# A change to a kernel

A Trainium2 kernel in Tile. Each change is traced through the code before it is run; then its result is given, and at the end why.

## The inputs

From the reference program:

~~~python
D_MODEL = 1024
BATCH = 1
SEQ = 256
DEPTH = 1
DEC_BATCH = 1
DEC_SEQ = 512
PAST_LEN = 128
HEAD_DIM = 64
N_HEADS_A = D_MODEL // (2 * HEAD_DIM)
N_HEADS_B = D_MODEL // (2 * HEAD_DIM)
N_KV_B = 2
GQA_GROUP = N_HEADS_B // N_KV_B
WIDTH_A = N_HEADS_A * HEAD_DIM
WIDTH_B = N_HEADS_B * HEAD_DIM
MIX_WIDTH = WIDTH_A + WIDTH_B
KV_WIDTH_B = N_KV_B * HEAD_DIM
IN_COLS = 3 * WIDTH_A + WIDTH_B + 2 * KV_WIDTH_B
DILATED_BRANCHES = ((128, 1), (512, 4), (2048, 16))
WINDOW_B = 128
BLOCK_B = 128
ROPE_THETA = 500000.0
ROPE_DIM = HEAD_DIM // 4
D_FF = 4 * D_MODEL
EPS = 1e-6
NEG_BIG = -1e30
kernel_name = "hymba_dilated_swa_encoder"
_drawn_inputs = setup_inputs
def setup_inputs(seed: int = 0) -> dict:
    key = jax.random.key(seed)
    ks = jax.random.split(key, 16)
    f32 = jnp.float32
    def gain(k, n):
        return 1.0 + 0.01 * jax.random.normal(k, (DEPTH, n), f32)
    return {
        "x_prompt": jax.random.normal(ks[0], (BATCH, SEQ, D_MODEL), f32),
        "x_sample": jax.random.normal(ks[1], (DEC_BATCH, DEC_SEQ, D_MODEL), f32),
        "norm_attn": gain(ks[2], D_MODEL),
        "w_in": jax.random.normal(ks[3], (DEPTH, D_MODEL, IN_COLS), f32) * D_MODEL ** -0.5,
        "q_norm_a": gain(ks[4], HEAD_DIM),
        "k_norm_a": gain(ks[5], HEAD_DIM),
        "q_norm_b": gain(ks[6], HEAD_DIM),
        "k_norm_b": gain(ks[7], HEAD_DIM),
        "sink_b": 0.5 * jax.random.normal(ks[8], (DEPTH, N_HEADS_B), f32),
        "out_norm_a": gain(ks[9], WIDTH_A),
        "out_norm_b": gain(ks[10], WIDTH_B),
        "w_o": jax.random.normal(ks[11], (DEPTH, MIX_WIDTH, D_MODEL), f32) * MIX_WIDTH ** -0.5,
        "norm_mlp": gain(ks[12], D_MODEL),
        "w_up": jax.random.normal(ks[13], (DEPTH, D_MODEL, D_FF), f32) * D_MODEL ** -0.5,
        "w_down": jax.random.normal(ks[14], (DEPTH, D_FF, D_MODEL), f32) * D_FF ** -0.5,
    }
def setup_inputs(seed=0):
    import zlib
    import numpy as np
    out = dict(_drawn_inputs(seed))
    spreads = {}
    factors = {'norm_attn': 4.259,
     'q_norm_a': 8.0,
     'k_norm_a': 8.0,
     'q_norm_b': 8.0,
     'k_norm_b': 8.0,
     'sink_b': 8.0,
     'out_norm_a': 8.0,
     'out_norm_b': 8.0,
     'norm_mlp': 7.547}
    for name, (base, spread) in spreads.items():
        noise = np.random.default_rng([zlib.crc32(name.encode()), seed]).standard_normal(out[name].shape)
        drawn = base * np.exp(spread * noise) if base else spread * noise
        out[name] = __import__('jax').numpy.asarray(drawn.astype(out[name].dtype))
    for name, factor in factors.items():
        out[name] = (out[name] * factor).astype(out[name].dtype)
    return out
~~~

## The kernel

This version passes the check below. Lines that stand in the diff are not repeated here, as marked.

~~~python
from contextlib import ExitStack
import concourse.bass as bass
import concourse.tile as tile
from concourse import mybir
from concourse._compat import with_exitstack
from concourse.masks import make_identity
F32 = mybir.dt.float32
F32R = mybir.dt.float32r
AF = mybir.ActivationFunctionType
ALU = mybir.AluOpType
AX = mybir.AxisListType
P = 128
D = 1024
HD = 64
NF = 32
FC = 4
EPS = 1e-6
# ... lines 18 to 24 stand in the diff
    sb = ctx.enter_context(tc.tile_pool(name="sb", bufs=1))
    ps = ctx.enter_context(tc.tile_pool(name="ps", bufs=1, space=bass.MemoryType.PSUM))
    def heap(shape, dt, name):
        return sb.tile(shape, dt, tag="heap", name=name, bufs=NHEAP)
    def acc(name):
        return ps.tile([P, 512], F32, tag="acc", name=name, bufs=4)
    def att(name):
        return ps.tile([P, 512], F32, tag="att", name=name, bufs=4)
    ident = sb.tile([P, P], F32, name="ident")
    make_identity(nc, ident)
# ... lines 35 to 47 stand in the diff
    def load_w(src, shape, name):
        with tc.high_priority(offset=600):
            raw = sb.tile(shape, F32, tag="raw", name=name + "r", bufs=3)
            hi = sb.tile(shape, F32R, tag="whi", name=name + "h", bufs=NW)
            lo = sb.tile(shape, F32R, tag="wlo", name=name + "l", bufs=NW)
# ... lines 53 to 68 stand in the diff
        nc.tensor.matmul(out, xh, wl, start=False, stop=False)
        nc.tensor.matmul(out, xl, wh, start=False, stop=stop)
    junk_n = [0]
    def junk(w=512):
# ... lines 73 to 79 stand in the diff
    def load_x(b):
        b.xT = []
        per = 1024 // b.n
        for u in range(8 // per):
# ... lines 84 to 123 stand in the diff
        sq = junk()[:, :w]
        nc.scalar.activation(sq, pt[:, :w], AF.Square, scale=rxt)
        sm = sb.tile([P, 3, 8], F32, tag="sm3", name=name + "s", bufs=4)
        nc.vector.reduce_sum(sm[:, 0, :nh], sq.rearrange("p (h d) -> p h d", d=HD), axis=AX.X)
        rsqrt_mean(sm[:, 2, :nh], sm[:, 0, :nh], HD, sm[:, 1, :nh])
        nc.gpsimd.tensor_scalar(sm[:, 0, :nh], sm[:, 2, :nh], rxt, None, op0=ALU.mult)
        qn = sb.tile([P, 8, HD], F32, tag="t2", name=name, bufs=NT2)
        nc.vector.tensor_mul(qn[:, :nh], pt[:, :w].rearrange("p (h d) -> p h d", d=HD),
                             sm[:, 0, :nh, None].to_broadcast([P, nh, HD]))
        return qn
    def rope(t, qn, parts, name):
        tmp = sb.tile([P, 2, 8, 16], F32, tag="rp", name=name, bufs=2)
        for h0, nh, g in parts:
            hs = slice(h0, h0 + nh)
            for i, tab in ((0, T1), (1, T2)):
                nc.gpsimd.tensor_tensor(tmp[:, i, hs], qn[:, hs, 0:16],
                                        tab[:, t, g, None, :].to_broadcast([P, nh, 16]), op=ALU.mult)
        h0, h1 = parts[0][0], parts[-1][0] + parts[-1][1]
        hs = slice(h0, h1)
        nc.gpsimd.tensor_sub(qn[:, hs, 0:8], tmp[:, 0, hs, 0:8], tmp[:, 1, hs, 8:16])
        nc.gpsimd.tensor_add(qn[:, hs, 8:16], tmp[:, 0, hs, 8:16], tmp[:, 1, hs, 0:8])
    def to_T(qn, npair, name):
        pt = att(name)
        for i in range(npair):
            nc.tensor.transpose(pt[:, i * P:(i + 1) * P],
                                qn[:, 2 * i:2 * i + 2].rearrange("p h d -> p (h d)"), ident)
        return pt
    def gained(hi, lo, src, g):
        nc.scalar.activation(hi, src, AF.Copy, scale=gv[:, g:g + 1])
        nc.vector.scalar_tensor_tensor(lo, src, gv[:, g:g + 1], hi.bitcast(F32),
                                       op0=ALU.mult, op1=ALU.subtract)
    def hilo(b, name):
        if b is P_:
            t = heap([P, 2, 2, b.n], F32R, name)
            return t[:, 0], t[:, 1]
        return [heap([P, 2, b.n], F32R, name + x) for x in "hl"]
    def evac_qkA(b, half):
        q = hilo(b, f"qA{b.nm}{half}")
        k = hilo(b, f"kA{b.nm}{half}")
# ... lines 163 to 282 stand in the diff
        if grp == 1:
            e = sb.tile([P, 4, 8], F32, tag="sink", name=f"e{b.nm}", bufs=1)
            nc.vector.tensor_sub(e[:, :b.nt], NM[:, ts, hs],
                                 nsink[:, None, :].to_broadcast([P, b.nt, 8]))
            nc.scalar.activation(e[:, :b.nt], e[:, :b.nt], AF.Exp)
            nc.vector.tensor_add(LS[:, ts, hs], LS[:, ts, hs], e[:, :b.nt])
        nc.vector.reciprocal(LS[:, ts, hs], LS[:, ts, hs])
        sm = sb.tile([P, 3, 4], F32, tag="smo", name=f"smo{b.nm}{grp}", bufs=2)
        for t in range(b.nt):
            o = b.o[grp][:, t]
            o3 = o.rearrange("p (h d) -> p h d", d=HD)
            nc.vector.tensor_mul(o3, o3, LS[:, b.t0 + t, hs, None].to_broadcast([P, 8, HD]))
            nc.scalar.activation(junk(), o, AF.Square, accum_out=sm[:, 0, t:t + 1])
# ... lines 296 to 308 stand in the diff
            h = sb.tile([P, b.nt, 512], F32, tag="o" + b.nm, name=f"h{b.nm}{n}", bufs=2)
            nc.sync.dma_start(
# ... lines 311 to 323 stand in the diff
        per = 1024 // b.n
        b.hn = [[heap([P, per, b.n], F32R, f"hn{b.nm}{u}{x}") for x in "hl"] for u in range(8 // per)]
        sm = sb.tile([P, 4, 4], F32, tag="smh", name=f"smh{b.nm}", bufs=2)
        for t in range(b.nt):
            for n in range(2):
# ... lines 329 to 383 stand in the diff
            hi = heap([P, D], F32R, f"wd{f}h")
            lo = heap([P, D], F32R, f"wd{f}l")
# ... lines 386 to 397 stand in the diff
    T1 = sb.tile([P, 4, 4, 16], F32, name="T1")
    T2 = sb.tile([P, 4, 4, 16], F32, name="T2")
    MA = sb.tile([P, 896], F32, name="MA")
    MB = sb.tile([P, 384], F32, name="MB")
    nsink = sb.tile([P, 8], F32, name="nsink")
    NM = sb.tile([P, 6, 16], F32, name="NM")
# ... lines 404 to 461 stand in the diff
    f = np.float32
    c = np.ascontiguousarray
    xs, xp = np.asarray(x_sample)[0], np.asarray(x_prompt)[0]
    w = np.asarray(w_in)[0]
    ar = {"x": np.concatenate([xs, xp], 0)}
    ar["xTs"] = c(xs.T.reshape(4, 2, P, 512).transpose(0, 2, 1, 3))
    ar["xTp"] = c(xp.T.reshape(2, 4, P, 256).transpose(0, 2, 1, 3))
    qa, ka, va = w[:, 0:512], w[:, 512:1024], w[:, 1024:1536]
    qb, kb, vb = w[:, 1536:2048], w[:, 2048:2176], w[:, 2176:2304]
    qb = qb.reshape(D, 2, 4, HD).transpose(0, 2, 1, 3).reshape(D, 512)
    cols = [np.concatenate([qa[:, :256], ka[:, :256]], 1), va,
            np.concatenate([qa[:, 256:], ka[:, 256:]], 1), qb]
    for i, m in enumerate(cols):
        ar[f"w_in{i}"] = c(m.reshape(4, 2, P, 512).transpose(0, 2, 1, 3))
    ar["w_in4"] = c(np.concatenate([kb, vb], 1).reshape(2, 4, P, 256).transpose(0, 2, 1, 3))
    ar["w_o"] = c(np.asarray(w_o)[0].reshape(4, 2, P, 2, 512).transpose(3, 0, 2, 1, 4))
    ar["w_up"] = c(np.asarray(w_up)[0].reshape(8, P, NF, P).transpose(2, 1, 0, 3))
    ar["w_down"] = c(np.asarray(w_down)[0])
    ar["gat"] = c(np.asarray(norm_attn)[0].reshape(8, P).T)
    ar["gqk"] = np.stack([np.asarray(g)[0] for g in (q_norm_a, k_norm_a, q_norm_b, k_norm_b)])
    ar["go"] = np.concatenate([np.asarray(out_norm_a)[0], np.asarray(out_norm_b)[0]])[None]
    ar["gm"] = np.asarray(norm_mlp)
    ar["sink"] = np.asarray(sink_b)
    inv = f(500000.0) ** (-np.arange(8, dtype=f) * f(2.0) / f(16))
    ang = np.arange(512, dtype=f)[:, None] * inv[None, :]
    cs = np.stack([np.cos(ang), np.sin(ang)]).astype(f)
    ar["rope"] = c(np.concatenate([cs, cs], -1).reshape(2, 4, P, 16).transpose(2, 0, 1, 3))
    d = np.arange(896)[None, :] - 384 - np.arange(P)[:, None]
    ad = np.abs(d)
    n = (ad <= 64) + 1 * ((d % 4 == 0) & (ad <= 256)) + 1 * (d % 16 == 0)
    ar["mA"] = np.where(n > 0, -np.log(np.maximum(n, 1)), BIG).astype(f)
    d = np.arange(384)[None, :] - P - np.arange(P)[:, None]
    ar["mB"] = np.where(np.abs(d) <= 128, 0.0, BIG).astype(f)
    return ar
def kernel(**inputs):
    import numpy as np
    import concourse.bacc as bacc
    from concourse.bass_utils import run_bass_kernel_spmd
    nc = bacc.Bacc("TRN2", target_bir_lowering=False, num_devices=1)
    arrays = _layouts(**inputs)
    aps = {n: nc.dram_tensor(n, v.shape, mybir.dt.from_np(v.dtype), kind="ExternalInput").ap()
           for n, v in arrays.items()}
    for n, s in (("yp", 256), ("ys", 512)):
        aps[n] = nc.dram_tensor(n, (s, D), F32, kind="ExternalOutput").ap()
    with tile.TileContext(nc) as tc:
        tile_encoder(tc, aps)
    r = run_bass_kernel_spmd(nc, [arrays], core_ids=[0])
    return tuple(r.results[0][n][None] for n in ("yp", "ys"))
~~~

## The check

Each version is built for the chip and then run in the instruction-level simulator with its race detector on. The run must end, and the outputs must be finite and agree with the reference within bounds. A version can fail by a data race, a semaphore race, a deadlock, NaN or inf, wrong values, a read of memory that it has not written, or a refusal by the build. The simulator fills memory that was never written with NaN and refuses most reads of bytes that still belong to an earlier tile. Tile gives a tile its slot at its first write; tiles of one tag take their slots in the order in which the code first writes them, while other ready work may be reordered; a deadlock over slots is found when the kernel is built.

## Change 1, to the kernel above

~~~diff
--- before.py
+++ after.py
@@ -18,7 +18,11 @@
 BIG = 1e30
 NHEAP = 28
 NW = 3
-NT2 = 8
+NPR = 4
+LAT = 8.0
+MM, TR = 0.216, 0.109
+RATIO = 1.4, 1.4, 0.65, 1.1
+NT2 = 4
 @with_exitstack
 def tile_encoder(ctx: ExitStack, tc: tile.TileContext, a):
     nc = tc.nc
@@ -35,13 +39,43 @@
     mhalf = sb.tile([P, 8], F32, name="mhalf")
     nc.gpsimd.memset(mhalf, -0.5)
     rx = sb.tile([P, 6], F32, name="rx")
-    sx = sb.tile([P, 6], F32, name="sx")
+    ones = sb.tile([P, 1], F32, name="ones")
+    nc.gpsimd.memset(ones, 1.0)
     gat = sb.tile([P, 8], F32, name="gat")
     nc.sync.dma_start(gat, a["gat"])
     def rsqrt_mean(out, ss, n, tmp):
         w = ss.shape[-1]
         nc.vector.tensor_scalar(tmp, ss, 1.0 / n, EPS, op0=ALU.mult, op1=ALU.add)
         nc.gpsimd.tensor_tensor(out, tmp, mhalf[:, :w], op=ALU.pow)
+    clk = [0.0]
+    later = []
+    def tick(c):
+        clk[0] += c
+        while later and later[0][0] <= clk[0]:
+            later.pop(0)[1]()
+    def defer(dt, f):
+        later.append((clk[0] + dt, f))
+    def flush():
+        while later:
+            later.pop(0)[1]()
+    def run(s):
+        for c in s:
+            tick(c)
+    def pace(main, fill, ratio):
+        f = 0.0
+        for c in main:
+            tick(c)
+            f += c * ratio
+            while f > 0:
+                d = next(fill, 0)
+                if not d:
+                    break
+                tick(d)
+                f -= d
+    def until(fill, done):
+        while not done():
+            c = next(fill)
+            tick(c if c else 1.0)
     def split(raw, hi, lo):
         nc.scalar.activation(hi, raw, AF.Copy)
         nc.vector.tensor_sub(lo, raw, hi.bitcast(F32))
@@ -53,16 +87,25 @@
             nc.sync.dma_start(raw, src)
             split(raw, hi, lo)
         return hi, lo
-    def load_xT(src, k0, nk, n, name):
+    def load_xT(b, u, nk, n):
+        name = f"xT{b.nm}{u}"
         raw = sb.tile([P, nk, n], F32, tag="raw", name=name + "r", bufs=3)
         hi = heap([P, nk, n], F32R, name + "h")
         lo = heap([P, nk, n], F32R, name + "l")
-        nc.sync.dma_start(raw, src)
+        nc.sync.dma_start(raw, a["xT" + b.nm][u])
         for j in range(nk):
-            g = gat[:, k0 + j:k0 + j + 1]
+            k = u * nk + j
+            g = gat[:, k:k + 1]
             nc.scalar.activation(hi[:, j], raw[:, j], AF.Copy, scale=g)
             nc.vector.scalar_tensor_tensor(lo[:, j], raw[:, j], g, hi[:, j].bitcast(F32),
                                            op0=ALU.mult, op1=ALU.subtract)
+        if u == 0:
+            b.xq = heap([P, nk, n], F32, name + "q")
+            nc.scalar.activation(b.xq, raw, AF.Square)
+        else:
+            sq = heap([P, nk, n], F32, name + "q")
+            nc.scalar.activation(sq, raw, AF.Square)
+            nc.gpsimd.tensor_add(b.xq, b.xq, sq)
         return hi, lo
     def mm3(out, xh, xl, wh, wl, start, stop):
         nc.tensor.matmul(out, xh, wh, start=start, stop=False)
@@ -73,7 +116,8 @@
         junk_n[0] += 1
         return sb.tile([P, w], F32, tag="t2", name=f"junk{junk_n[0]}", bufs=NT2)
     class Batch:
-        pass
+        def __init__(self):
+            self.done = set()
     S_, P_ = Batch(), Batch()
     S_.n, S_.t0, S_.nt, S_.nm = 512, 0, 4, "s"
     P_.n, P_.t0, P_.nt, P_.nm = 256, 4, 2, "p"
@@ -84,40 +128,48 @@
             b.xT.append(None)
     def xT_unit(b, u):
         per = 1024 // b.n
-        src = a["xT" + b.nm][u]
-        b.xT[u] = load_xT(src, u * per, per, b.n, f"xT{b.nm}{u}")
+        b.xT[u] = load_xT(b, u, per, b.n)
     def xT_slice(b, k, t):
         per = 1024 // b.n
         h, l = b.xT[k // per]
         j = k % per
         return h[:, j, t * P:(t + 1) * P], l[:, j, t * P:(t + 1) * P]
     def x_stats(b):
+        per = 1024 // b.n
+        pt = att(f"xs{b.nm}")
         for t in range(b.nt):
-            raw = sb.tile([P, D], F32, tag="raw", name=f"xn{b.nm}{t}", bufs=3)
-            nc.sync.dma_start(raw, a["x"][(b.t0 + t) * P:(b.t0 + t + 1) * P, :])
-            nc.scalar.activation(raw, raw, AF.Square, accum_out=sx[:, b.t0 + t:b.t0 + t + 1])
-        s = slice(b.t0, b.t0 + b.nt)
-        tmp = sb.tile([P, 6], F32, tag="sm", name=f"rxt{b.nm}", bufs=4)
-        rsqrt_mean(rx[:, s], sx[:, s], D, tmp[:, :b.nt])
+            for j in range(per):
+                nc.tensor.matmul(pt[:, t:t + 1], b.xq[:, j, t * P:(t + 1) * P], ones,
+                                 start=(t == 0 and j == 0), stop=(t == b.nt - 1 and j == per - 1),
+                                 skip_group_check=True)
+        tmp = sb.tile([P, 4], F32, tag="sm", name=f"rxt{b.nm}", bufs=2)
+        nc.vector.tensor_scalar(tmp[:, :b.nt], pt[:, :b.nt], 1.0 / D, EPS, op0=ALU.mult, op1=ALU.add)
+        nc.gpsimd.tensor_tensor(rx[:, b.t0:b.t0 + b.nt], tmp[:, :b.nt], mhalf[:, :b.nt], op=ALU.pow)
     def project(b, c, width, evac, first=False):
         nk = 1024 // width
-        pts = [acc(f"pj{b.nm}{c}_{t}") for t in range(b.nt)]
+        per = 1024 // b.n
+        pts = None
         for u in range(8 // nk):
             if first:
-                per = 1024 // b.n
                 for v in range(u * nk // per, ((u + 1) * nk - 1) // per + 1):
                     if b.xT[v] is None:
                         xT_unit(b, v)
             wh, wl = load_w(a[f"w_in{c}"][u], [P, nk, width], f"wi{b.nm}{c}_{u}")
-            if first and u == 3:
-                x_stats(b)
+            if pts is None:
+                pts = [acc(f"pj{b.nm}{c}_{t}") for t in range(b.nt)]
             for t in range(b.nt):
                 for j in range(nk):
                     k = u * nk + j
                     xh, xl = xT_slice(b, k, t)
                     mm3(pts[t][:, :width], xh, xl, wh[:, j], wl[:, j], k == 0, k == 7)
+                yield 3 * nk * MM * width / 512
+        if first:
+            x_stats(b)
         for t in range(b.nt):
-            evac(t, pts[t])
+            f = evac(t, pts[t])
+            if f:
+                defer(LAT + 2 * t, f)
+        b.done.add(c)
     def head_norm(b, t, pt, nh, name):
         rxt = rx[:, b.t0 + t:b.t0 + t + 1]
         w = nh * HD
@@ -163,120 +215,183 @@
         def evac(t, pt):
             qn = head_norm(b, t, pt, 8, f"qn{b.nm}{half}_{t}")
             rope(t, qn, ((0, 4, 0), (4, 4, 1)), f"rp{b.nm}{half}_{t}")
-            pT = to_T(qn, 4, f"qT{b.nm}{half}_{t}").rearrange("p (i n) -> p i n", i=4)
-            ts = slice(t * P, (t + 1) * P)
-            gained(q[0][:, :, ts], q[1][:, :, ts], pT[:, 0:2], 0)
-            gained(k[0][:, :, ts], k[1][:, :, ts], pT[:, 2:4], 1)
+            def rest():
+                pT = to_T(qn, 4, f"qT{b.nm}{half}_{t}").rearrange("p (i n) -> p i n", i=4)
+                ts = slice(t * P, (t + 1) * P)
+                gained(q[0][:, :, ts], q[1][:, :, ts], pT[:, 0:2], 0)
+                gained(k[0][:, :, ts], k[1][:, :, ts], pT[:, 2:4], 1)
+            return rest
         return q, k, evac
-    def evac_v(b, name, nh, tag):
+    def v_split(b, t, pt, vt):
+        rxt = rx[:, b.t0 + t:b.t0 + t + 1]
+        src = pt.rearrange("p (h d) -> p h d", d=HD)
+        nc.scalar.activation(vt[:, :, 0], src, AF.Copy, scale=rxt)
+        nc.vector.scalar_tensor_tensor(vt[:, :, 1], src, rxt, vt[:, :, 0].bitcast(F32),
+                                       op0=ALU.mult, op1=ALU.subtract)
+    def evac_v(b):
         v = []
         def evac(t, pt):
-            rxt = rx[:, b.t0 + t:b.t0 + t + 1]
-            if tag is None:
-                vt = heap([P, nh, 2, HD], F32R, f"{name}{t}")
-            else:
-                vt = sb.tile([P, nh, 2, HD], F32R, tag=tag, name=f"{name}{t}", bufs=4)
-            v.append(vt)
-            src = pt.rearrange("p (h d) -> p h d", d=HD)
-            nc.scalar.activation(vt[:, :, 0], src, AF.Copy, scale=rxt)
-            nc.vector.scalar_tensor_tensor(vt[:, :, 1], src, rxt, vt[:, :, 0].bitcast(F32),
-                                           op0=ALU.mult, op1=ALU.subtract)
+            v.append(heap([P, 8, 2, HD], F32R, f"vA{b.nm}{t}"))
+            v_split(b, t, pt, v[t])
         return v, evac
     def evac_qB(b):
         q = [hilo(b, f"qB{b.nm}{i}") for i in range(2)]
         def evac(t, pt):
             qn = head_norm(b, t, pt, 8, f"qnB{b.nm}_{t}")
             rope(t, qn, ((0, 8, 2),), f"rpB{b.nm}_{t}")
-            pT = to_T(qn, 4, f"qTB{b.nm}_{t}").rearrange("p (i n) -> p i n", i=4)
-            ts = slice(t * P, (t + 1) * P)
-            for i in range(2):
-                gained(q[i][0][:, :, ts], q[i][1][:, :, ts], pT[:, 2 * i:2 * i + 2], 2)
+            def rest():
+                pT = to_T(qn, 4, f"qTB{b.nm}_{t}").rearrange("p (i n) -> p i n", i=4)
+                ts = slice(t * P, (t + 1) * P)
+                for i in range(2):
+                    gained(q[i][0][:, :, ts], q[i][1][:, :, ts], pT[:, 2 * i:2 * i + 2], 2)
+            return rest
         return q, evac
     def evac_kvB(b):
-        kk = heap([P, 2, b.n], F32R, f"kB{b.nm}")
-        k = (kk[:, 0], kk[:, 1])
-        v, ev = evac_v(b, f"vB{b.nm}", 2, "vB")
+        kk = heap([P, 1024], F32R, f"kB{b.nm}")
+        vv = kk[:, 512:] if b is P_ else heap([P, 1024], F32R, f"vB{b.nm}")
+        k = (kk[:, 0:b.n], kk[:, b.n:2 * b.n])
+        v = [vv[:, 256 * t:256 * t + 256].rearrange("p (h x d) -> p h x d", h=2, x=2) for t in range(b.nt)]
         def evac(t, pt):
             qn = head_norm(b, t, pt, 2, f"knB{b.nm}_{t}")
             rope(t, qn, ((0, 2, 3),), f"rkB{b.nm}_{t}")
-            pT = to_T(qn, 1, f"kTB{b.nm}_{t}")
-            ts = slice(t * P, (t + 1) * P)
-            gained(k[0][:, ts], k[1][:, ts], pT[:, 0:P], 3)
-            ev(t, pt[:, P:2 * P])
+            v_split(b, t, pt[:, P:2 * P], v[t])
+            def rest():
+                pT = to_T(qn, 1, f"kTB{b.nm}_{t}")
+                ts = slice(t * P, (t + 1) * P)
+                gained(k[0][:, ts], k[1][:, ts], pT[:, 0:P], 3)
+            return rest
         return k, v, evac
-    def attend(b, pair, q, k, v, heads, kt, mask, col, sink):
-        nm = f"{b.nm}{pair}"
-        for g in range(b.nt // 2):
-            qts = (2 * g, 2 * g + 1)
-            lo_k = min(kt(qt)[0] for qt in qts)
-            hi_k = max(kt(qt)[1] for qt in qts)
-            PT = [[heap_pt(f"PT{nm}_{g}{j}{x}") for x in "hl"] for j in range(2)]
-            for qt in qts:
-                k0, k1 = kt(qt)
-                w = (k1 - k0) * P
-                sc = [att(f"sc{nm}_{qt}{j}") for j in range(2)]
-                for x, y in ((0, 0), (0, 1), (1, 0)):
-                    for j in range(2):
-                        pr = slice(j * HD, (j + 1) * HD)
-                        nc.tensor.matmul(sc[j][:, :w], q[x][pr, qt * P:(qt + 1) * P],
-                                         k[y][pr, k0 * P:k1 * P], start=(x + y == 0), stop=(x == 1))
+    def attend(b, groups):
+        small = b is P_
+        steps = [(G, i) for G in groups for i in range(2)]
+        state = {}
+        def scores(G, i):
+            nm, q, k, v, heads, g, kt, mask, col, sink = G
+            qt = 2 * g + i
+            k0, k1 = kt(qt)
+            w = (k1 - k0) * P
+            sc = [att(f"sc{nm}_{qt}{j}") for j in range(2)]
+            for x, y in ((0, 0), (0, 1), (1, 0)):
                 for j in range(2):
-                    h = heads[j]
-                    tt = sb.tile([P, 512], F32, tag="t2", name=f"pr{nm}_{qt}{j}", bufs=NT2)
-                    nm_ap = NM[:, b.t0 + qt, h:h + 1]
-                    nc.vector.tensor_tensor_reduce(
-                        tt[:, :w], sc[j][:, :w], mask(qt, k0, w), scale=1.0,
-                        scalar=BIG if sink is None else sink[:, h - 8:h - 7],
-                        op0=ALU.add, op1=ALU.min, accum_out=nm_ap)
-                    nc.scalar.activation(tt[:, :w], tt[:, :w], AF.Exp, bias=nm_ap, scale=-1.0,
-                                         accum_out=LS[:, b.t0 + qt, h:h + 1])
+                    pr = slice(j * HD, (j + 1) * HD)
+                    nc.tensor.matmul(sc[j][:, :w], q[x][pr, qt * P:(qt + 1) * P],
+                                     k[y][pr, k0 * P:k1 * P], start=(x + y == 0), stop=(x == 1))
+            tts = []
+            for j in range(2):
+                h = heads[j]
+                tt = sb.tile([P, 512], F32, tag="prob", name=f"pr{nm}_{qt}{j}", bufs=NPR)
+                nm_ap = NM[:, b.t0 + qt, h:h + 1]
+                nc.vector.tensor_tensor_reduce(
+                    tt[:, :w], sc[j][:, :w], mask(qt, k0, w), scale=1.0,
+                    scalar=BIG if sink is None else sink[:, h - 8:h - 7],
+                    op0=ALU.add, op1=ALU.min, accum_out=nm_ap)
+                nc.scalar.activation(tt[:, :w], tt[:, :w], AF.Exp, bias=nm_ap, scale=-1.0,
+                                     accum_out=LS[:, b.t0 + qt, h:h + 1])
+                tts.append(tt)
+            state[id(G), i] = tts
+            return 6 * MM * w / 512
+        def probs_T(G, i):
+            nm, q, k, v, heads, g, kt, mask, col, sink = G
+            qt = 2 * g + i
+            k0, k1 = kt(qt)
+            w = (k1 - k0) * P
+            lo_k = min(kt(2 * g)[0], kt(2 * g + 1)[0])
+            if i == 0:
+                if small:
+                    both = [heap([P, 2, 2, 256], F32R, f"PT{nm}_{g}{x}") for x in "hl"]
+                    PT = [[x[:, j] for x in both] for j in range(2)]
+                else:
+                    both = None
+                    PT = [[heap([P, 4, 256], F32R, f"PT{nm}_{g}{j}{x}") for x in "hl"] for j in range(2)]
+                state[id(G)] = PT, both
+            PT, both = state[id(G)]
+            tts = state[id(G), i]
+            qs = slice(i * P, (i + 1) * P)
+            ks = slice(k0 - lo_k, k1 - lo_k)
+            if small:
+                pt = att(f"pt{nm}_{qt}")
+                for j in range(2):
+                    for kb in range(2):
+                        nc.tensor.transpose(pt[:, (2 * j + kb) * P:(2 * j + kb + 1) * P],
+                                            tts[j][:, kb * P:(kb + 1) * P], ident)
+                src = pt.rearrange("p (i n) -> p i n", n=P)
+                hi, lo = (x.rearrange("p j k q -> p (j k) q")[:, :, qs] for x in both)
+                nc.scalar.activation(hi, src, AF.Copy)
+                nc.vector.tensor_sub(lo, src, hi.bitcast(F32))
+            else:
+                for j in range(2):
                     pt = att(f"pt{nm}_{qt}{j}")
-                    for i in range(k1 - k0):
-                        nc.tensor.transpose(pt[:, i * P:(i + 1) * P], tt[:, i * P:(i + 1) * P], ident)
+                    for n in range(k1 - k0):
+                        nc.tensor.transpose(pt[:, n * P:(n + 1) * P], tts[j][:, n * P:(n + 1) * P], ident)
                     src = pt[:, :w].rearrange("p (i n) -> p i n", n=P)
-                    qs = slice((qt - qts[0]) * P, (qt - qts[0] + 1) * P)
-                    ks = slice(k0 - lo_k, k1 - lo_k)
                     nc.scalar.activation(PT[j][0][:, ks, qs], src, AF.Copy)
                     nc.vector.tensor_sub(PT[j][1][:, ks, qs], src, PT[j][0][:, ks, qs].bitcast(F32))
+            return 2 * (k1 - k0) * TR
+        def values(G):
+            nm, q, k, v, heads, g, kt, mask, col, sink = G
+            PT, _ = state[id(G)]
+            lo_k = min(kt(2 * g)[0], kt(2 * g + 1)[0])
+            hi_k = max(kt(2 * g)[1], kt(2 * g + 1)[1])
             po = att(f"po{nm}_{g}")
             first = True
             for j in range(2):
                 for kb in range(lo_k, hi_k):
-                    use = [qt for qt in qts if kt(qt)[0] <= kb < kt(qt)[1]]
-                    q0, q1 = (use[0] - qts[0]) * P, (use[-1] - qts[0] + 1) * P
+                    use = [i for i in range(2) if kt(2 * g + i)[0] <= kb < kt(2 * g + i)[1]]
+                    q0, q1 = use[0] * P, (use[-1] + 1) * P
                     for x in range(2):
                         nc.tensor.matmul(po[:, 256 * j + q0:256 * j + q1], v(kb, j),
                                          PT[j][x][:, kb - lo_k, q0:q1], start=first,
                                          stop=(j == 1 and kb == hi_k - 1 and x == 1),
                                          skip_group_check=True)
                         first = False
-            oT = sb.tile([P, 512], F32, tag="t2", name=f"oT{nm}_{g}", bufs=NT2)
+            oT = sb.tile([P, 512], F32, tag="oT", name=f"oT{nm}_{g}", bufs=2)
             nc.scalar.activation(oT, po, AF.Copy)
+            state[id(G), "o"] = oT
+            return 4 * (hi_k - lo_k) * TR
+        def outs(G):
+            nm, q, k, v, heads, g, kt, mask, col, sink = G
+            oT = state[id(G), "o"]
             pb = att(f"pb{nm}_{g}")
             for i in range(4):
                 nc.tensor.transpose(pb[:, i * P:(i + 1) * P], oT[:, i * P:(i + 1) * P], ident)
             for j in range(2):
                 hc = col(heads[j])
                 nc.vector.reduce_sum(
-                    b.o[heads[j] // 8][:, qts[0]:qts[0] + 2, hc * HD:(hc + 1) * HD],
+                    b.o[heads[j] // 8][:, 2 * g:2 * g + 2, hc * HD:(hc + 1) * HD],
                     pb[:, 256 * j:256 * j + 256].rearrange("p (t x d) -> p t d x", t=2, x=2), axis=AX.X)
-    def heap_pt(name):
-        return heap([P, 4, 256], F32R, name)
-    def attend_A(b, half, q, k, v):
+            return 4 * TR
+        yield scores(*steps[0])
+        for n, (G, i) in enumerate(steps):
+            c = 0
+            if n + 1 < len(steps):
+                c += scores(*steps[n + 1])
+                yield c
+                c = 0
+            c += probs_T(G, i)
+            if i == 0 and n >= 2:
+                c += values(steps[n - 1][0])
+            if i == 1 and n >= 3:
+                c += outs(steps[n - 2][0])
+            yield c
+        yield values(groups[-1])
+        yield outs(groups[-1])
+    def groups_A(b, half, q, k, v):
         for pr in range(2):
             h0 = 4 * half + 2 * pr
-            attend(b, f"A{h0}", (q[0][:, pr], q[1][:, pr]), (k[0][:, pr], k[1][:, pr]),
-                   lambda kb, j, h0=h0: v[kb][:, h0 + j].rearrange("p x d -> p (x d)"),
-                   (h0, h0 + 1), lambda qt: (0, b.nt),
-                   lambda qt, k0, w: MA[:, 384 - P * qt:384 - P * qt + w], lambda h: h, None)
-    def attend_B(b, q, k, v):
+            for g in range(b.nt // 2):
+                yield (f"{b.nm}A{h0}", (q[0][:, pr], q[1][:, pr]), (k[0][:, pr], k[1][:, pr]),
+                       lambda kb, j, h0=h0: v[kb][:, h0 + j].rearrange("p x d -> p (x d)"),
+                       (h0, h0 + 1), g, lambda qt: (0, b.nt),
+                       lambda qt, k0, w: MA[:, 384 - P * qt:384 - P * qt + w], lambda h: h, None)
+    def groups_B(b, q, k, v):
         for pr in range(4):
             qq = q[pr // 2]
-            attend(b, f"B{pr}", (qq[0][:, pr % 2], qq[1][:, pr % 2]), k,
-                   lambda kb, j: v[kb][:, j].rearrange("p x d -> p (x d)"),
-                   (8 + pr, 12 + pr), lambda qt: (max(0, qt - 1), min(b.nt, qt + 2)),
-                   lambda qt, k0, w: MB[:, (k0 - qt + 1) * P:(k0 - qt + 1) * P + w],
-                   lambda h: h - 8, nsink)
+            for g in range(b.nt // 2):
+                yield (f"{b.nm}B{pr}", (qq[0][:, pr % 2], qq[1][:, pr % 2]), k,
+                       lambda kb, j: v[kb][:, j].rearrange("p x d -> p (x d)"),
+                       (8 + pr, 12 + pr), g, lambda qt: (max(0, qt - 1), min(b.nt, qt + 2)),
+                       lambda qt, k0, w: MB[:, (k0 - qt + 1) * P:(k0 - qt + 1) * P + w],
+                       lambda h: h - 8, nsink)
     def mix_norm(b, grp):
         ts = slice(b.t0, b.t0 + b.nt)
         hs = slice(8 * grp, 8 * grp + 8)
@@ -296,13 +411,16 @@
             rsqrt_mean(sm[:, 2, t:t + 1], sm[:, 0, t:t + 1], 512, sm[:, 1, t:t + 1])
             nc.vector.scalar_tensor_tensor(o, o, sm[:, 2, t:t + 1], go[:, 512 * grp:512 * grp + 512],
                                            op0=ALU.mult, op1=ALU.mult)
-            pt = att(f"mx{b.nm}{grp}{t}")
-            for i in range(4):
-                nc.tensor.transpose(pt[:, i * P:(i + 1) * P], o[:, i * P:(i + 1) * P], ident)
-            src = pt.rearrange("p (i n) -> p i n", n=P)
-            ks = slice(4 * grp, 4 * grp + 4)
-            nc.scalar.activation(b.mx[t][0][:, ks], src, AF.Copy)
-            nc.vector.tensor_sub(b.mx[t][1][:, ks], src, b.mx[t][0][:, ks].bitcast(F32))
+    def mix_T(b, grp, t):
+        o = b.o[grp][:, t]
+        m = heap([P, 2, 4, P], F32R, f"mx{b.nm}{grp}{t}")
+        b.mx[t, grp] = m
+        pt = att(f"mx{b.nm}{grp}{t}")
+        for i in range(4):
+            nc.tensor.transpose(pt[:, i * P:(i + 1) * P], o[:, i * P:(i + 1) * P], ident)
+        src = pt.rearrange("p (i n) -> p i n", n=P)
+        nc.scalar.activation(m[:, 0], src, AF.Copy)
+        nc.vector.tensor_sub(m[:, 1], src, m[:, 0].bitcast(F32))
     def out_proj(b):
         b.h = []
         for n in range(2):
@@ -311,13 +429,17 @@
                 h, a["x"][b.t0 * P:(b.t0 + b.nt) * P, n * 512:(n + 1) * 512].rearrange("(t p) d -> p t d", p=P))
             b.h.append(h)
         for n in range(2):
-            pts = [acc(f"wo{b.nm}{n}_{t}") for t in range(b.nt)]
+            pts = None
             for u in range(4):
                 wh, wl = load_w(a["w_o"][n, u], [P, 2, 512], f"wo{b.nm}{n}_{u}")
+                if pts is None:
+                    pts = [acc(f"wo{b.nm}{n}_{t}") for t in range(b.nt)]
                 for t in range(b.nt):
                     for j in range(2):
                         k = 2 * u + j
-                        mm3(pts[t], b.mx[t][0][:, k], b.mx[t][1][:, k], wh[:, j], wl[:, j], k == 0, k == 7)
+                        m = b.mx[t, k // 4]
+                        mm3(pts[t], m[:, 0, k % 4], m[:, 1, k % 4], wh[:, j], wl[:, j], k == 0, k == 7)
+                    yield 6 * MM
             for t in range(b.nt):
                 nc.vector.tensor_add(b.h[n][:, t], b.h[n][:, t], pts[t])
     def mlp_norm(b):
@@ -329,55 +451,73 @@
                 nc.scalar.activation(junk(), b.h[n][:, t], AF.Square, accum_out=sm[:, n, t:t + 1])
             nc.gpsimd.tensor_add(sm[:, 2, t:t + 1], sm[:, 0, t:t + 1], sm[:, 1, t:t + 1])
             rsqrt_mean(sm[:, 2, t:t + 1], sm[:, 2, t:t + 1], D, sm[:, 3, t:t + 1])
-            ts = slice(t * P, (t + 1) * P)
             for n in range(2):
                 hs = sb.tile([P, 512], F32, tag="t2", name=f"hs{b.nm}{t}{n}", bufs=NT2)
                 nc.vector.scalar_tensor_tensor(hs, b.h[n][:, t], sm[:, 2, t:t + 1],
                                                gm[:, 512 * n:512 * n + 512], op0=ALU.mult, op1=ALU.mult)
-                pt = att(f"hT{b.nm}{t}{n}")
-                for i in range(4):
-                    nc.tensor.transpose(pt[:, i * P:(i + 1) * P], hs[:, i * P:(i + 1) * P], ident)
-                for c in range(4 // per):
-                    src = pt[:, c * per * P:(c + 1) * per * P].rearrange("p (i n) -> p i n", n=P)
-                    hi, lo = b.hn[n * 4 // per + c]
-                    nc.scalar.activation(hi[:, :, ts], src, AF.Copy)
-                    nc.vector.tensor_sub(lo[:, :, ts], src, hi[:, :, ts].bitcast(F32))
-    def mlp():
-        for c in range(NF // FC):
-            us = [[heap([P, 2, 512], F32R, f"us{c}{i}{x}") for x in "hl"] for i in range(FC // 2)]
-            up = [heap([P, FC, 256], F32R, f"up{c}{x}") for x in "hl"]
-            for i in range(FC):
-                f = c * FC + i
-                wh, wl = load_w(a["w_up"][f], [P, 8, P], f"wu{f}")
-                for b in (S_, P_):
-                    per = 1024 // b.n
-                    pt = acc(f"u{f}{b.nm}")
-                    o = pt[:, :b.n]
-                    for k in range(8):
-                        hi, lo = (x[:, k % per] for x in b.hn[k // per])
-                        nc.tensor.matmul(o, wh[:, k], hi, start=(k == 0), stop=False)
-                        nc.tensor.matmul(o, wh[:, k], lo, start=False, stop=False)
-                        nc.tensor.matmul(o, wl[:, k], hi, start=False, stop=(k == 7))
-                    r = sb.tile([P, 512], F32, tag="t2", name=f"r{f}{b.nm}", bufs=NT2)[:, :b.n]
-                    r2 = sb.tile([P, 512], F32, tag="t2", name=f"q{f}{b.nm}", bufs=NT2)[:, :b.n]
-                    uh, ul = (us[i // 2][x][:, i % 2] if b is S_ else up[x][:, i] for x in range(2))
-                    nc.scalar.activation(r, o, AF.Relu)
-                    nc.scalar.activation(uh, r, AF.Square)
-                    nc.vector.tensor_mul(r2, r, r)
-                    nc.vector.tensor_sub(ul, r2, uh.bitcast(F32))
-            wd = [load_wd(c * FC + i) for i in range(FC)]
-            for b in (S_, P_):
-                for t in range(b.nt):
-                    ts = slice(t * P, (t + 1) * P)
-                    for n in range(2):
-                        pt = acc(f"y{c}{b.nm}{t}{n}")
-                        ns = slice(n * 512, (n + 1) * 512)
-                        for i in range(FC):
-                            uh, ul = (us[i // 2][x][:, i % 2, ts] if b is S_ else up[x][:, i, ts] for x in range(2))
-                            mm3(pt, uh, ul, wd[i][0][:, ns], wd[i][1][:, ns], i == 0, i == FC - 1)
-                        nc.vector.tensor_add(b.h[n][:, t], b.h[n][:, t], pt)
-                        if c == NF // FC - 1:
-                            nc.sync.dma_start(a["y" + b.nm][t * P:(t + 1) * P, ns], b.h[n][:, t])
+                defer(LAT + t, lambda t=t, n=n, hs=hs: mlp_T(b, t, n, hs))
+    def mlp_T(b, t, n, hs):
+        per = 1024 // b.n
+        ts = slice(t * P, (t + 1) * P)
+        pt = att(f"hT{b.nm}{t}{n}")
+        for i in range(4):
+            nc.tensor.transpose(pt[:, i * P:(i + 1) * P], hs[:, i * P:(i + 1) * P], ident)
+        for c in range(4 // per):
+            src = pt[:, c * per * P:(c + 1) * per * P].rearrange("p (i n) -> p i n", n=P)
+            hi, lo = b.hn[n * 4 // per + c]
+            nc.scalar.activation(hi[:, :, ts], src, AF.Copy)
+            nc.vector.tensor_sub(lo[:, :, ts], src, hi[:, :, ts].bitcast(F32))
+    def up(b, f, w, u):
+        per = 1024 // b.n
+        wh, wl = w
+        pt = acc(f"u{f}{b.nm}")
+        o = pt[:, :b.n]
+        for k in range(8):
+            hi, lo = (x[:, k % per] for x in b.hn[k // per])
+            nc.tensor.matmul(o, wh[:, k], hi, start=(k == 0), stop=False)
+            nc.tensor.matmul(o, wh[:, k], lo, start=False, stop=False)
+            nc.tensor.matmul(o, wl[:, k], hi, start=False, stop=(k == 7))
+        r = sb.tile([P, 512], F32, tag="prob", name=f"r{f}{b.nm}", bufs=NPR)[:, :b.n]
+        r2 = sb.tile([P, 512], F32, tag="t2", name=f"q{f}{b.nm}", bufs=NT2)[:, :b.n]
+        nc.scalar.activation(r, o, AF.Relu)
+        nc.scalar.activation(u[0], r, AF.Square)
+        nc.vector.tensor_mul(r2, r, r)
+        nc.vector.tensor_sub(u[1], r2, u[0].bitcast(F32))
+        return 24 * MM * b.n / 512
+    def chunk_tiles(c):
+        us = [[heap([P, 2, 512], F32R, f"us{c}{i}{x}") for x in "hl"] for i in range(FC // 2)]
+        up = [heap([P, FC, 256], F32R, f"up{c}{x}") for x in "hl"]
+        return {S_: [[us[i // 2][x][:, i % 2] for x in range(2)] for i in range(FC)],
+                P_: [[up[x][:, i] for x in range(2)] for i in range(FC)]}
+    def mlp_up(c, u, bs, ws=None):
+        for i in range(FC):
+            f = c * FC + i
+            w = ws[i] if ws else load_w(a["w_up"][f], [P, 8, P], f"wu{f}")
+            for b in bs:
+                yield up(b, f, w, u[b][i])
+    def mlp_down(c, u):
+        wd = [load_wd(c * FC + i) for i in range(FC)]
+        for b in (S_, P_):
+            for t in range(b.nt):
+                ts = slice(t * P, (t + 1) * P)
+                for n in range(2):
+                    pt = acc(f"y{c}{b.nm}{t}{n}")
+                    ns = slice(n * 512, (n + 1) * 512)
+                    for i in range(FC):
+                        uh, ul = (x[:, ts] for x in u[b][i])
+                        mm3(pt, uh, ul, wd[i][0][:, ns], wd[i][1][:, ns], i == 0, i == FC - 1)
+                    nc.vector.tensor_add(b.h[n][:, t], b.h[n][:, t], pt)
+                    if c == NF // FC - 1:
+                        nc.sync.dma_start(a["y" + b.nm][t * P:(t + 1) * P, ns], b.h[n][:, t])
+                    yield 3 * FC * MM
+    def load_wh(f):
+        with tc.high_priority(offset=300):
+            raw = sb.tile([P, 8, P], F32, tag="raw", name=f"wu{f}r", bufs=3)
+            hi = heap([P, 8, P], F32R, f"wu{f}h")
+            lo = heap([P, 8, P], F32R, f"wu{f}l")
+            nc.sync.dma_start(raw, a["w_up"][f])
+            split(raw, hi, lo)
+        return hi, lo
     def load_wd(f):
         with tc.high_priority(offset=300):
             raw = sb.tile([P, D], F32, tag="raw", name=f"wd{f}r", bufs=3)
@@ -386,12 +526,6 @@
             nc.sync.dma_start(raw, a["w_down"][f * P:(f + 1) * P, :])
             split(raw, hi, lo)
         return hi, lo
-    def start_batch(b):
-        load_x(b)
-        b.q0, b.k0, ev0 = evac_qkA(b, 0)
-        b.vA, evv = evac_v(b, f"vA{b.nm}", 8, None)
-        return ev0, evv
-    ev0, evv = start_batch(S_)
     gv = sb.tile([P, 4], F32, name="gv")
     gb = sb.tile([P, 4, 16], F32, name="gb")
     cc = sb.tile([P, 2, 4, 16], F32, name="cc")
@@ -404,58 +538,96 @@
     LS = sb.tile([P, 6, 16], F32, name="LS")
     def tables():
         for j in range(2):
-            nc.gpsimd.dma_start(gv[j * HD:(j + 1) * HD], a["gqk"].rearrange("g d -> d g"))
+            nc.sync.dma_start(gv[j * HD:(j + 1) * HD], a["gqk"].rearrange("g d -> d g"))
         for j in range(2):
             nc.gpsimd.memset(gv[j * HD:j * HD + 16], 1.0)
         for g in (0, 2):
             nc.vector.tensor_scalar(gv[:, g:g + 1], gv[:, g:g + 1], -(HD ** -0.5), None, op0=ALU.mult)
-        nc.gpsimd.dma_start(gb, a["gqk"][None, :, 0:16].to_broadcast([P, 4, 16]))
-        nc.gpsimd.dma_start(cc, a["rope"])
+        nc.sync.dma_start(gb, a["gqk"][None, :, 0:16].to_broadcast([P, 4, 16]))
+        nc.sync.dma_start(cc, a["rope"])
         for i, T in ((0, T1), (1, T2)):
             for t in range(4):
                 nc.vector.tensor_mul(T[:, t], gb, cc[:, i, t, None, :].to_broadcast([P, 4, 16]))
-        nc.gpsimd.dma_start(MA, a["mA"])
-        nc.gpsimd.dma_start(MB, a["mB"])
-        nc.gpsimd.dma_start(nsink, a["sink"].to_broadcast([P, 8]))
+        nc.sync.dma_start(MA, a["mA"])
+        nc.sync.dma_start(MB, a["mB"])
+        nc.sync.dma_start(nsink, a["sink"].to_broadcast([P, 8]))
         nc.vector.tensor_scalar(nsink, nsink, -1.0, None, op0=ALU.mult)
-    tables()
-    def qkv(b, ev0, evv, then):
+    def qkv(b):
+        b.xT = [None] * (b.n * 8 // 1024)
         b.o = [sb.tile([P, b.nt, 512], F32, tag="o" + b.nm, name=f"o{b.nm}{i}", bufs=2) for i in range(2)]
-        project(b, 0, 512, ev0, first=True)
-        project(b, 1, 512, evv)
-        then(0)
-        b.q1, b.k1, ev1 = evac_qkA(b, 1)
-        project(b, 2, 512, ev1)
-        then(1)
-        b.qB, evq = evac_qB(b)
-        project(b, 3, 512, evq)
-        b.kB, b.vB, evk = evac_kvB(b)
-        project(b, 4, 256, evk)
-        then(2)
-    def attention(b, i):
-        if i == 2:
-            attend_B(b, b.qB, b.kB, b.vB)
-        else:
-            attend_A(b, i, *((b.q1, b.k1) if i else (b.q0, b.k0)), b.vA)
-    def mix(b):
-        b.mx = [[heap([P, 8, P], F32R, f"mx{b.nm}{t}{x}") for x in "hl"] for t in range(b.nt)]
-        mix_norm(b, 0)
-        mix_norm(b, 1)
+        b.mx = {}
+        q0, k0, ev0 = evac_qkA(b, 0)
+        yield from project(b, 0, 512, ev0, first=True)
+        if b is S_:
+            tables()
+        b.vA, evv = evac_v(b)
+        yield from project(b, 1, 512, evv)
+        b.A0 = list(groups_A(b, 0, q0, k0, b.vA))
+        q1, k1, ev1 = evac_qkA(b, 1)
+        yield from project(b, 2, 512, ev1)
+        b.A1 = list(groups_A(b, 1, q1, k1, b.vA))
+        qB, evq = evac_qB(b)
+        yield from project(b, 3, 512, evq)
+        kB, vB, evk = evac_kvB(b)
+        yield from project(b, 4, 256, evk)
+        b.B = list(groups_B(b, qB, kB, vB))
+    def wait():
+        mark = later[-1] if later else None
+        while mark is not None and mark in later:
+            yield 0
+    def fills():
+        yield from qkv(S_)
+        yield from qkv(P_)
+    fill = fills()
+    until(fill, lambda: 1 in S_.done)
+    flush()
+    pace(attend(S_, S_.A0), fill, RATIO[0])
+    until(fill, lambda: 2 in S_.done)
+    flush()
+    pace(attend(S_, S_.A1), fill, RATIO[1])
+    until(fill, lambda: 4 in S_.done)
+    flush()
     go = heap([P, D], F32, "go")
-    nc.gpsimd.dma_start(go, a["go"].to_broadcast([P, D]))
-    qkv(S_, ev0, evv, lambda i: attention(S_, i))
-    qkv(P_, *start_batch(P_), lambda i: None)
-    mix(S_)
-    for i in range(3):
-        attention(P_, i)
-    mix(P_)
-    out_proj(S_)
+    nc.sync.dma_start(go, a["go"].to_broadcast([P, D]))
+    mix_norm(S_, 0)
+    pace(attend(S_, S_.B), fill, RATIO[2])
+    until(fill, lambda: 4 in P_.done)
+    mix_norm(S_, 1)
+    for grp in range(2):
+        for t in range(4):
+            defer(LAT * grp + 2 * t, lambda grp=grp, t=t: mix_T(S_, grp, t))
     gm = heap([P, D], F32, "gm")
-    nc.gpsimd.dma_start(gm, a["gm"].to_broadcast([P, D]))
-    mlp_norm(S_)
-    out_proj(P_)
+    def fills2():
+        yield from wait()
+        yield from out_proj(S_)
+        S_.done.add("o")
+        nc.sync.dma_start(gm, a["gm"].to_broadcast([P, D]))
+        mlp_norm(S_)
+        yield from wait()
+        yield from mlp_up(0, u0, (S_,), w0)
+    fill = fills2()
+    pace(attend(P_, P_.A0), fill, RATIO[3])
+    pace(attend(P_, P_.A1), fill, RATIO[3])
+    mix_norm(P_, 0)
+    pace(attend(P_, P_.B), fill, RATIO[3])
+    mix_norm(P_, 1)
+    for grp in range(2):
+        for t in range(2):
+            defer(LAT * grp + 2 * t, lambda grp=grp, t=t: mix_T(P_, grp, t))
+    w0 = [load_wh(f) for f in range(FC)]
+    u0 = chunk_tiles(0)
+    until(fill, lambda: "o" in S_.done and len(P_.mx) == 4)
+    run(out_proj(P_))
     mlp_norm(P_)
-    mlp()
+    for c in fill:
+        tick(c if c else 1.0)
+    flush()
+    run(mlp_up(0, u0, (P_,), w0))
+    run(mlp_down(0, u0))
+    for c in range(1, NF // FC):
+        u = chunk_tiles(c)
+        run(mlp_up(c, u, (S_, P_)))
+        run(mlp_down(c, u))
 def _layouts(x_prompt, x_sample, norm_attn, w_in, q_norm_a, k_norm_a, q_norm_b, k_norm_b,
              sink_b, out_norm_a, out_norm_b, w_o, norm_mlp, w_up, w_down):
     import numpy as np
~~~

### Trace

1. The diff, hunk by hunk.
 - Constants: `NPR = 4`, `LAT`, `MM, TR`, `RATIO`; `NT2` 8 to 4.
 - `sx` goes, `ones` comes; a cooperative clock (`tick`, `defer`, `flush`, `pace`, `until`).
 - `load_xT` adds squares into heap tile `b.xq`; `x_stats` sums them with matmuls against `ones` into an `att` bank.
 - `project` becomes a generator that defers the closure `evac` returns.
 - The evacs split into an immediate part and `rest`; B-group k/v move from tag "vB" to the heap.
 - `attend` becomes a pipelined generator with tags "prob" and "oT"; `mix_T`, `mlp_T`, `mlp_up`, `mlp_down` and `load_wh` are split out.
 - `tables()` moves its DMAs from gpsimd to sync and is now called inside `qkv`.
 - The top-level order is rewritten around `fills()` and `fills2()`.

2. SBUF space. Did the new tags grow the pool? Before: "t2" 8 x 2 KiB plus "vB" 4 x 1 KiB is 20 KiB. After: "t2" 8, "prob" 8, "oT" 2 x 2 = 4, again 20 KiB. "sm" shrinks, `ones` takes the place of `sx`, and every new heap shape is at most 4 KiB. The total does not grow.

3. PSUM. "acc" and "att" keep four banks each, eight in all. In `x_stats` only `start=(t == 0 and j == 0)` clears bits. The Trainium skill's PSUM page says `first_mm` clears the written-bits of the whole 2 KiB bank over the written quadrants, and later matmuls overwrite where the bit is clear and add where it is set. With M = 128 all quadrants are cleared; column 1's first matmul overwrites and its second adds. For S, per = 2 and t runs 0 to 3; for P, per = 4 and t runs 0 to 1. Each column receives its own sum.

4. `b.xq`. For u = 0 the ScalarE square writes it; for u = 1, 2, 3 `nc.gpsimd.tensor_add(b.xq, b.xq, sq)` reads two SBUF tiles and writes SBUF, legal for GpSimd. `x_stats` runs after the last u, so all squares are in. The square uses `raw` without `gat`, as the old row sum did. The sum over partitions and j covers all 1024 features.

5. The first trip of the new driver. `until(fill, lambda: 1 in S_.done)` calls `next(fill)`, which enters `qkv(S_)`: it makes `b.o`, calls `evac_qkA(b, 0)`, then `yield from project(b, 0, 512, ev0, first=True)`. With nk = 2, u runs 0 to 3 and t 0 to 3, 16 yields of 1.296. After the 16th, still inside `project`, come `x_stats(b)` and `f = evac(t, pts[t])` for t = 0 to 3. Only then does `project` return, and only then does `if b is S_: tables()` run.

6. What does `evac` read in that window? Its immediate part is `qn = head_norm(...)` and `rope(t, qn, ((0, 4, 0), (4, 4, 1)), ...)`; only `to_T` and `gained` lie in `rest`. `head_norm` reads `rx`, written by `x_stats` just before. `rope` runs `for i, tab in ((0, T1), (1, T2))` with `tab[:, t, g, None, :]` as an input of `nc.gpsimd.tensor_tensor`. For t = 0 it reads T1[:, 0, 0], T2[:, 0, 0], then g = 1; for t = 3 the slices at index 3. That is 16 reads of T1 and T2.

7. Does any earlier line write T1 or T2? `T1 = sb.tile([P, 4, 4, 16], F32, name="T1")` only makes the tile. The writer is `nc.vector.tensor_mul(T[:, t], gb, cc[...])` inside `tables()`. The old text called `tables()` at top level before `qkv(S_, ev0, evv, ...)`; that line is removed, and the only call left is the one after project 0. The driver between the definition and the first `until` contains no other call. So all 16 reads precede every write in code order.

8. Could reordering rescue it? Dependencies are recorded from the order in which instructions are traced: a read followed by a write makes the write wait for the read. The tensor_mul into T1 must therefore follow `rope` of project 0. Also, a tile gets its slot at its first write, so T1 has none when `rope` reads it. The defer mechanism does not help, because `rope` is not deferred.

9. Does `gv` share the fault? `gained` reads `gv`, but in `rest`, pushed with `defer(LAT + 2 * t, f)`, due 8.0 later at the soonest. The next `tick` comes only at project 1's first yield, after `tables()` has been traced. `gv` is safe. MA, MB and nsink are read in `scores`, which starts after project 1; those are written too.

10. Names bound late. `fills2` uses `w0` and `u0`, assigned after the P attends. Its first `wait()` holds until the last `mix_T` of S at 14.0. P's A0 cost is 4 x 1.084 + 2 x 1.308 = 6.95, A1 the same, 13.9 together, so `out_proj(S_)` (32 yields of 1.296, 41.5) starts in B, whose 13.9 x 1.1 = 15.3 does not finish it. The names are bound before `mlp_up(0, u0, ...)`.

11. Heap slots, 28. During S's A0: 8 xT, 4 q0/k0, 4 vA, 4 q1/k1 and two groups of PT, 8, make 28. In A1 qB replaces q0/k0, again 28. Project 4's evac first writes vB after the last S read of xT, which frees 8. P's tiles then come: 4 xT, 2 for q0/k0 and 2 vA on top of 22 is 30 if two PT groups are alive. A waiting write there can be served by the matmuls of `values`, which need only heap tiles already placed, provided PSUM "att" slots do not run out behind it. This stays tight and is not settled here.

12. Re-used "o" slots. `h` of S shares "os" with `b.o`; its DMA is traced after `wait()` has seen every `mix_T` of S. For P, `run(out_proj(P_))` follows `len(P_.mx) == 4`, two groups by two tiles. The reads are all traced first.

13. Weighing. The heap margin is a possible fault. The reads of T1 and T2 ahead of their only writer are certain on every schedule, since the trace order fixes the dependency. The likeliest form is a refused read of memory never written (NaN fill, or a tile without a slot), before any output exists; a build-time refusal of the unplaced read is the second possibility. The forecast is a failure by an unwritten read in `rope` of S's first projection.

Verdict before the run: it reads memory that it has not written, or goes out of bounds (chance of passing: 4 in 100).

### Result

The version read memory that it had not written, or went out of bounds.

~~~text
RuntimeError: Attempt to read data for sbuf tensor T1_76 (id: 14) accessed memory that's uninitialized
~~~

## Trying a fix

Steps 5 to 7 found this fault: `T1_76` is the table that `rope` reads in S's first projection before `tables()` is traced. The repair must trace `tables()` ahead of `evac`; beside `x_stats` it still follows project 0's loads.

~~~diff
--- before.py
+++ after.py
@@ -165,4 +165,6 @@
                 yield 3 * nk * MM * width / 512
         if first:
+            if b is S_:
+                tables()
             x_stats(b)
         for t in range(b.nt):
@@ -559,6 +561,4 @@
         q0, k0, ev0 = evac_qkA(b, 0)
         yield from project(b, 0, 512, ev0, first=True)
-        if b is S_:
-            tables()
         b.vA, evv = evac_v(b)
         yield from project(b, 1, 512, evv)
~~~

`tables()` now writes T1 and T2 before any `rope`, once, for S only; `gv`, MA, MB and nsink stay ahead of their readers. No tile is added. The heap remains tight: when the last group of S's A1 is placed, 14 S tiles, 8 PT and 4 P xT make 26; the 2 P q0/k0 come right after, exactly 28 if both PT groups are still alive, and P's vA comes later. The four "t2" slots just hold four deferred `qn`. A second fault hidden behind the first is the main remaining risk. Chance of passing: 86 in 100.

The patched version passed the check.

The run confirms that the write now precedes its readers, and that no second fault that the check sees, slot deadlock included, was hidden behind the first; the patched version was not run on a chip. The patch cures the fault. It keeps the call behind project 0's loads and matmuls, and gives up only the place after the evacs: the table work is now traced ahead of `x_stats`. The two edits were tested only together.

## Why change 1 failed

The deciding rule is that a producer must be traced before its first reader, because Tile derives dependencies from the traced order; the code and the message show it broken, and the patch that passed, which moves only the call, bears it out. Before the change, the top-level `tables()` call ahead of `qkv(S_, ev0, evv, ...)` kept it. The message does not name the reading instruction; only `rope` reads T1, and its first multiply is the likely one.

A chip would be harmed (not run): the code would rotate the queries and keys of S's first A heads with leftover SBUF bytes.

The trace in hindsight. Steps 5 to 7 and the first half of step 8 decided it. Step 1 is false in "B-group k/v move from tag "vB" to the heap": k was already a heap tile, and only v used that tag. Step 4's "for u = 1, 2, 3" holds for S; P has two units, so only u = 1 adds. Step 8's "so T1 has none" is not borne out, and step 13 left a build refusal open: the message shows a built program reading a placed SBUF tensor. Step 11's heap doubt, left open, is settled: the patched version keeps those heap lines and passed.

To carry over. When a setup call is moved, list every read of what it writes, whether that read is traced at once or deferred, and check that the write is traced before it.
